# A change to a kernel

A Trainium2 kernel in Tile. Each change is traced through the code before it is run; then its result is given, and at the end why.

## The inputs

From the reference program:

~~~python
D_MODEL = 1024
BATCH = 1
SEQ = 256
DEPTH = 1
MIX_WIDTH = D_MODEL
ATT_HEADS = 8
ATT_HEAD_DIM = 64
ATT_W = ATT_HEADS * ATT_HEAD_DIM
ROPE_DIM = ATT_HEAD_DIM // 4
ROPE_THETA = 500000.0
MOBA_BLOCK = 256
MOBA_TOPK = 3
Q_BLOCK = 64
MLSTM_HEADS = 4
MLSTM_QK_DIM = 64
MLSTM_V_DIM = 128
ML_QK_W = MLSTM_HEADS * MLSTM_QK_DIM
ML_V_W = MLSTM_HEADS * MLSTM_V_DIM
MLSTM_CHUNK = 64
D_FF = 4 * D_MODEL
EPS = 1e-6
IN_SPLITS = (ATT_W, ATT_W, ATT_W, ML_QK_W, ML_QK_W, ML_V_W, ML_V_W, MLSTM_HEADS, MLSTM_HEADS)
IN_WIDTH = 3 * ATT_W + 2 * ML_QK_W + 2 * ML_V_W + 2 * MLSTM_HEADS
DEPTH_2 = 2
ATTN_HEADS = 4
HEAD_DIM = 64
ATTN_W = ATTN_HEADS * 2 * HEAD_DIM
ROT_DIM = HEAD_DIM // 4
Q_BLOCK_2 = 128
CONV_W = 512
CONV_K = 31
D_FF_2 = ((int(math.ceil(8 * D_MODEL / 3)) + 255) // 256) * 256
N_BRANCH = 2
Q_OFF = 0
K_OFF = Q_OFF + ATTN_W
V_OFF = K_OFF + ATTN_W
C_OFF = V_OFF + ATTN_W
G_OFF = C_OFF + 2 * CONV_W
N_IN = G_OFF + N_BRANCH * D_MODEL
N_MOD = 6
def setup_inputs(seed=0):
    out = dict(first_inputs(seed))
    for name, value in second_inputs(seed + 1).items():
        if name != "x":
            out[name + "_2"] = value
    return out
def setup_inputs(seed=0):
    import zlib
    import numpy as np
    out = dict(_drawn_inputs(seed))
    spreads = {}
    factors = {'b_igate': 28.357,
     'g_mlstm_out': 3.505,
     'g_mix_post': 3.405,
     'g_mlp_pre': 4.018,
     'g_mlp_post': 4.231,
     'ada_b_2': 3.423,
     'norm1_g_2': 8.0,
     'lambda_q1_2': 6.925,
     'lambda_k1_2': 5.012,
     'subln_g_2': 38.71,
     'dw_conv_b_2': 25.402,
     'conv_ln_g_2': 45.947,
     'conv_ln_b_2': 43.769,
     'norm2_g_2': 8.0,
     'final_g_2': 32.152,
     'lambda_q2_2': 2.698}
    for name, (base, spread) in spreads.items():
        noise = np.random.default_rng([zlib.crc32(name.encode()), seed]).standard_normal(out[name].shape)
        drawn = base * np.exp(spread * noise) if base else spread * noise
        out[name] = __import__('jax').numpy.asarray(drawn.astype(out[name].dtype))
    for name, factor in factors.items():
        out[name] = (out[name] * factor).astype(out[name].dtype)
    return out
~~~

## The kernel

This version passes the check below. Parts that the changes do not touch are left out, as marked.

~~~python
import math
from collections import deque
from contextlib import ExitStack
import numpy as np
import concourse.bass as bass
import concourse.tile as tile
from concourse import mybir
from concourse._compat import with_exitstack
FT = mybir.dt.float32
FR = mybir.dt.float32r
I32 = mybir.dt.int32
AF = mybir.ActivationFunctionType
OP = mybir.AluOpType
PSUM = bass.MemoryType.PSUM
D = 1024
S = 256
KC = D // 128
NL = 2
FF1 = 4096
FF2 = 2816
THETA = 500000.0
NEG = -1e30
HB, RB, XB = 9, 8, 4
SLACK = 2
HOLD0, HOLDZ, HOLDF = 8, 8, 7
CAP = 6
POOL = 0.75
QKV_TAPS, QKV_POOL = 6, 1.0
GATE_TAPS, GATE_POOL = 4, 1.0
LN_POOL = 0.75
ADA = ((6, 10, 2), (22, 43, 19), (64, 69, 1), (80, 104, 22), (138, 151, 4))
LAG = 3
PRE1, PRE2 = 3, 2
UPC, GAC = (3, 1), (3, 2)
TAIL = 5
ST = (1, 1, 4, 1)
EARLY, CHAIN, TWO = 1, 3, 0
GATES = 3
LN = (1, 2, 2)
SIG = (1, 2)
FDEL, ZDEL = 2, 3
RED, ROWD = 5, 8
ATT = (0, 1, 2, 4, 5, 6, 7)
COLS1 = dict(aq=(0, 512), ak=(512, 512), av=(1024, 512), mq=(1536, 256), mk=(1792, 256), mv=(2048, 512),
             mo=(2560, 512))
ORDER1 = ("av", "mq", "mk", "mv", "mo")
LAM0 = [0.8 - 0.6 * math.exp(-0.3 * l) for l in range(NL)]
@with_exitstack
def tile_hybrid_then_diff(ctx: ExitStack, tc: tile.TileContext, I, out: bass.AP):
    nc = tc.nc
    V, A, G, T = nc.vector, nc.scalar, nc.gpsimd, nc.tensor
    cst = ctx.enter_context(tc.tile_pool(name="cst", bufs=1))
    wp = ctx.enter_context(tc.tile_pool(name="wp", bufs=1))
    sb = ctx.enter_context(tc.tile_pool(name="sb", bufs=1))
    pp = ctx.enter_context(tc.tile_pool(name="pp", bufs=1, space=PSUM))
    ctx.enter_context(tc.manual_schedule())
    def acc_tile():
        return pp.tile([128, 512], FT, name="bank", bufs=8)
    ps_tile = acc_tile
    def sc_tile():
        return sb.tile([128, 512], FT, name="sc", bufs=3)
    def st_tile():
        return sb.tile([128, 8], FT, name="st", bufs=12)
    def xn_tile(shape=(128, 1024)):
        return sb.tile(list(shape), FT, name="xn", bufs=2)
    def row_tile(src, off=0, n=1024, name="row"):
        t = sb.tile([128, 1024], FT, name=name)
        nc.sync.dma_start(t[:, :n], bass.AP(tensor=src.tensor, offset=src.offset + off, ap=[[0, 128], [1, n]]))
        return t
    plan = []
    def w_rows(w, r0, tag):
        plan.append((tag, w[r0:r0 + 256, :].rearrange("(k p) n -> p k n", p=128), "r"))
    def w_cols(w, c0, n, tag, part=None, kind="k"):
        v = w[:, c0:c0 + n].rearrange("(k p) n -> p k n", p=128)
        plan.append((tag, v if part is None else v[:, 4 * part:4 * part + 4, :], kind))
    def w_block(w, c0, tag):
        for u in range(2):
            w_cols(w, c0, 512, tag, u)
    def w_pair(*specs):
        for u in range(2):
            for w, c0, tag in specs:
                w_cols(w, c0, 512, tag, u)
    def ada_units(layer):
        aw = I["ada_w_2"][layer]
        for vec in range(6):
            for n in range(2):
                for u in range(2):
                    c0 = vec * 1024 + n * 512
                    v = aw[u * 512:(u + 1) * 512, c0:c0 + 512]
                    yield (("ada", layer, vec, n, u), v.rearrange("(k p) n -> p k n", p=128), "a")
    def plan_ffn(ng, pre, ups, down):
        def up(g):
            for w, c0, tag in ups:
                w_cols(w, c0 + g * 256, 256, tag, kind="c" if g < UPC[0] or g >= ng - UPC[1] else "k")
        for g in range(pre, LAG):
            up(g)
        for g in range(LAG, ng):
            up(g)
            w_rows(down[0], (g - LAG) * 256, down[1])
        for g in range(ng - LAG, ng):
            w_rows(down[0], g * 256, down[1])
    w1 = I["w_in"][0]
    def plan_block1():
        w_pair((w1, 0, "aq"), (w1, 512, "ak"))
        for tag in ORDER1:
            c0, n = COLS1[tag]
            if n == 512:
                w_block(w1, c0, tag)
            else:
                w_cols(w1, c0, n, tag, kind="c")
        for r in range(4):
            w_rows(I["w_out"][0], r * 256, "out1")
        up = I["w_up"][0]
        w_cols(up, 0, 512, "up", 0)
        w_cols(up, 512, 256, "up")
        w_cols(up, 0, 512, "up", 1)
        plan_ffn(FF1 // 256, PRE1, ((up, 0, "up"),), (I["w_down"][0], "down"))
    def plan_layer(l):
        w = I["w_in_2"][l]
# ... lines 120 to 122 left out
        for j in range(8):
            w_cols(w, 2560 + j * 256, 256, "gate", kind="c" if j < GAC[0] or j >= 8 - GAC[1] else "k")
        for j in range(2):
            w_cols(I["w_attn_o_2"][l], j * 512, 512, "ao", kind="c")
# ... lines 127 to 130 left out
        wf = I["w_ffn_in_2"][l]
        w_pair((wf, 0, "fg"), (wf, FF2, "fu"))
        plan_ffn(FF2 // 256, PRE2, ((wf, 0, "fg"), (wf, FF2, "fu")), (I["w_ffn_out_2"][l], "fo"))
    plan_block1()
    for l in range(NL):
        plan_layer(l)
    at = {}
    slots = [lo + j * (hi - lo) // n for lo, hi, n in ADA for j in range(n)]
    for u, i in zip((u for l in range(NL) for u in ada_units(l)), slots, strict=True):
        at.setdefault(i, []).append(u)
    main = list(plan)
    plan.clear()
    for i, u in enumerate(main):
        plan.append(u)
        plan.extend(at.get(i, ()))
    raws = {}
    halves = {}
    rot = dict(n=0.0, pool=POOL, cap=1 << 30, slack=SLACK, busy=False)
    state = dict(dma=0, step=0, made=0, taken=0, done=0)
    labels = []
    def issue_dma():
        if state["dma"] >= 2 * len(plan):
            return
        j, h = divmod(state["dma"], 2)
        tag, v, kind = plan[j]
        a, b = v.shape[1:]
        v = v[:, :, h * (b // 2):(h + 1) * (b // 2)] if kind == "c" else v[:, h * (a // 2):(h + 1) * (a // 2), :]
        r = wp.tile([128, 1024], FT, name="raw", bufs=RB)[:, 0:v.shape[1] * v.shape[2]]
        r = r.rearrange("p (a b) -> p a b", a=v.shape[1])
        nc.sync.dma_start(r, v)
        raws[j, h] = r
        state["dma"] += 1
    def split(r, shape):
        n = shape[0] * shape[1]
        hi = wp.tile([128, 1024], FR, name="whi", bufs=HB)
        lo = wp.tile([128, 1024], FR, name="wlo", bufs=HB)
        hi = hi[:, :n].rearrange("p (a b) -> p a b", a=shape[0])
        lo = lo[:, :n].rearrange("p (a b) -> p a b", a=shape[0])
        A.activation(hi, r, AF.Copy)
        rot["n"] += rot["pool"]
        if rot["n"] >= 1.0:
            rot["n"] -= 1.0
            G.tensor_sub(lo, r, hi.bitcast(FT))
        else:
            V.tensor_sub(lo, r, hi.bitcast(FT))
        return hi, lo
    def do_step():
        j, h = divmod(state["step"], 2)
        tag, v, kind = plan[j]
        r = raws.pop((j, h))
        if kind == "a":
            ada_step(tag, r, h)
        else:
            halves[state["made"]] = split(r, (r.shape[1], r.shape[2]))
            labels.append(tag)
            state["made"] += 1
        state["step"] += 1
        issue_dma()
    def pump(most=99):
        while state["step"] < 2 * len(plan) and most > 0:
            most -= 1
            if plan[state["step"] // 2][2] != "a" and (
                    state["made"] >= min(state["done"] + HB - rot["slack"], rot["cap"])):
                break
            do_step()
    def take(tag):
        i = state["taken"]
        assert i < state["made"] and labels[i] == tag, (i, state, tag, labels[i:i + 2])
        state["taken"] = i + 1
        return halves.pop(i)
    pend = deque()
    chain = deque()
    fills = deque()
    fills2 = deque()
    bg = deque()
    delayed = []
    rate = dict(bg=4)
    def later(n, fn):
        delayed.append([n, fn])
    def step_gen(q):
        while q:
            try:
                next(q[0])
                return
            except StopIteration:
                q.popleft()
    def done():
        state["done"] += 1
        tick()
    def tick():
        for d in list(delayed):
            d[0] -= 1
            if d[0] <= 0:
                delayed.remove(d)
                d[1]()
        step_gen(fills)
        step_gen(fills2)
        if not rot["busy"]:
            step_gen(folds)
        pump()
        for _ in range(rate["bg"]):
            step_gen(bg)
    def drain_q(q):
        while q:
            step_gen(q)
    def settle(t):
        if t == 1:
            drain_q(pend)
    def mm3(o, lh, ll, rh, rl, start, stop):
        T.matmul(o, lh, rh, start=start, stop=False)
        T.matmul(o, lh, rl, start=False, stop=False)
        T.matmul(o, ll, rh, start=False, stop=stop)
    def mm_tok(o, xT, k, t, w, kk, cs, start, stop):
        ts = slice(t * 128, t * 128 + 128)
        mm3(o, xT[:, 0, k, ts], xT[:, 1, k, ts], w[0][:, kk, cs], w[1][:, kk, cs], start, stop)
    def mm_col(o, xT, k, w, kk, cs, start, stop):
        h, lo = (xT[0], xT[1]) if isinstance(xT, list) else (xT[:, 0], xT[:, 1])
        mm3(o, w[0][:, kk, cs], w[1][:, kk, cs], h[:, k, :], lo[:, k, :], start, stop)
    def a_block(tag, xT):
        acc = [acc_tile(), acc_tile()]
        for i in range(4):
            w = take(tag)
            for kk in range(2):
                k = 2 * i + kk
                for t in range(2):
                    mm_tok(acc[t], xT, k, t, w, kk, slice(0, 512), k == 0, k == 7)
            if i == 3:
                yield acc
            done()
    def pair(*tags):
        return [(tag, b, 4 * u + 2 * i, 2) for u in range(2) for b, tag in enumerate(tags) for i in range(2)]
    def a2_block(seq, xT, before, evac, hold):
        rot["slack"] = 0
        rot["cap"] = state["taken"] + hold
        while state["made"] < state["taken"] + hold:
            pump(1)
        rot["slack"] = SLACK
        ws = [take(tag) for tag, _, _, _ in seq[:hold]]
        def half(out, t, b, k0, kn, w):
            for kk in range(kn):
                k = k0 + kk
                mm_tok(out[b][:, 0:1024 // kn], xT, k, t, w, kk, slice(0, 1024 // kn), k == 0, k == 7)
        before(0)
        outs = []
        for t in range(2):
            if t == 1:
                rot["cap"] = 1 << 30
                if hold == len(seq):
                    evac(0, outs[0])
            outs.append([acc_tile(), acc_tile()])
            for q in range(hold):
                half(outs[t], t, *seq[q][1:], ws[q])
                if t == 0 and q == hold - 1 - EARLY:
                    before(1)
                if t == 1:
                    if q == len(seq) - 1:
                        evac(1, outs[1])
                    done()
        for q in range(hold, len(seq)):
            w = take(seq[q][0])
            for t in range(2):
                half(outs[t], t, *seq[q][1:], w)
                if q == len(seq) - 1:
                    evac(t, outs[t])
            done()
        rot["busy"] = False
    def b_block(tag, xT, after):
        ps = ps_tile().rearrange("p (c t) -> p c t", c=2)
        w = take(tag)
        if w[0].shape[1] == 8:
            for c in range(2):
                if c == 1:
                    w = take(tag)
                for k in range(8):
                    mm_col(ps[:, c, :], xT, k, w, k, slice(0, 128), k == 0, k == 7)
                if c == 1:
                    after(ps)
                done()
            return
        w = w, take(tag)
        for c in range(2):
            for k in range(8):
                mm_col(ps[:, c, :], xT, k, w[k // 4], k % 4, slice(c * 128, c * 128 + 128), k == 0, k == 7)
                if (c, k) == (1, 3):
                    state["done"] += 1
            if c == 0:
                tick()
        after(ps)
        done()
    def b4_half(tag, xT, after):
        ps = ps_tile().rearrange("p (c t) -> p c t", c=2)
        w = take(tag)
        for c in range(2):
            for k in range(4):
                mm_col(ps[:, c, :], xT, k, w, k, slice(c * 128, c * 128 + 128), k == 0, k == 3)
        after(ps)
        done()
    def r_half(tag, xT, k, acc, start, stop):
        w = take(tag)
        for t in range(2):
            for n in range(2):
                mm_tok(acc[t][n], xT, k, t, w, 0, slice(n * 512, n * 512 + 512), start, stop)
        done()
    def r_tail(tag, srcs, acc, fin, cap, need=None, last=False):
        rot["slack"] = 0
        pump()
        ws = [take(tag) for _ in srcs]
        rot["cap"] = state["taken"] + cap
        def mm(t, n, i):
            mm_tok(acc[t][n], srcs[i][0], srcs[i][1], t, ws[i], 0, slice(n * 512, n * 512 + 512),
                   False, i == len(ws) - 1)
        g = fin(0)
        for n in range(2):
            for i in range(len(ws)):
                if need and n == 0:
                    step_gen(fills2)
                    need(srcs[i][1])
                mm(0, n, i)
            next(g, None)
        chain.append(g)
        rot["busy"] = True
        g = fin(1)
        ahead = range(len(ws) if last else TWO)
        for i in ahead:
            mm(1, 0, i)
        if last:
            next(g, None)
        for i in range(len(ws)):
            if i == CHAIN:
                drain_q(chain)
            for n in range(1 if i in ahead else 0, 2):
                mm(1, n, i)
            if i == len(ws) - 1:
                if not last:
                    next(g, None)
                next(g, None)
                pend.append(g)
            done()
    def small(dst, src):
        nc.sync.dma_start(dst, src)
    x = [sb.tile([128, D], FT, name=f"x{t}") for t in range(2)]
    su = sb.tile([128, 4096], FT, name="T16", bufs=2)
    rows = su[:, 0:128]
    rowa = su[:, 128:256]
    lamr = su[:, 256:768].rearrange("p (l i d) -> p l i d", l=2, i=4)
    wif = su[:, 768:1056].rearrange("p (k n) -> p k n", k=8)
    crow = su[:, 1056:2080].rearrange("p (l n) -> p l n", l=2)
    row0 = su[0:8, 2080:2208]
    small(x[0], I["x"][0, 0:128, :])
    small(row0, I["g_mix_pre"].rearrange("l (j p) -> (l j) p", p=128))
    for _ in range(XB):
        issue_dma()
    small(x[1], I["x"][0, 128:256, :])
    for _ in range(XB, RB):
        issue_dma()
    ident = cst.tile([128, 128], FT, name="ident")
    G.memset(ident, 0.0)
    G.affine_select(out=ident, in_=ident, compare_op=OP.not_equal, fill=1.0, base=0,
                    pattern=[[-1, 128]], channel_multiplier=1)
    nhalf = cst.tile([128, 8], FT, name="nhalf")
    G.memset(nhalf, -0.5)
    G.memset(su[:, 0:256], 0.0)
    G.memset(wif, 0.0)
    ones = cst.tile([128, 128], FT, name="ones")
    V.memset(ones, 1.0)
    def rstd(o, ss, inv_n, eps):
        n = ss.shape[-1]
        G.tensor_scalar(ss, ss, inv_n, eps, op0=OP.mult, op1=OP.add)
        G.tensor_tensor(o, ss, nhalf[:, :n], op=OP.pow)
    def rstd2(o, st, eps):
        G.tensor_scalar(st[:, 0:1], st[:, 0:1], st[:, 1:2], eps, op0=OP.add, op1=OP.add)
        G.tensor_tensor(o, st[:, 0:1], nhalf[:, 0:1], op=OP.pow)
    def halves_of(v):
        return [v[:, n * 512:(n + 1) * 512] for n in range(2)]
    def square(t, n, xn, st):
        A.activation(halves_of(xn)[n], halves_of(x[t])[n], AF.Square, scale=1.0 / 32, accum_out=st[:, n:n + 1])
    def scale_x(t, xn, st):
        rstd2(st[:, 2:3], st, 1e-6)
        v, o = halves_of(x[t]), halves_of(xn)
        V.tensor_scalar(o[0], v[0], st[:, 2:3], None, op0=OP.mult)
        A.activation(o[1], v[1], AF.Copy, scale=st[:, 2:3])
    def pre_scale(t, ahead=0):
        st = st_tile()
        xn = xn_tile()
        for n in range(2):
            square(t, n, xn, st)
        pump(ahead)
        scale_x(t, xn, st)
        return xn
    def pre_trans(t, xn, hT, gc, bc):
        ts = slice(t * 128, (t + 1) * 128)
        for r in range(2):
# ... lines 423 to 428 left out
            for q in qs:
                for j in range(2):
                    b = bc(2 * q + j) if bc else 0.0
                    v = ps[q][:, j, :]
                    if q % 2 == 0:
                        V.tensor_scalar(v, v, gc(2 * q + j), b, op0=OP.mult, op1=OP.add)
                    else:
                        A.activation(v, v, AF.Identity, scale=gc(2 * q + j), bias=b)
            for q in qs:
                split_T(hT[:, 0, 2 * q:2 * q + 2, ts], hT[:, 1, 2 * q:2 * q + 2, ts], ps[q][:, 0:2, :])
            yield
    def run(gen):
        for _ in gen:
            pass
    def post_norm(t, acc, grow, xn, sx):
        st = st_tile()
        tmp = [sc_tile(), sc_tile()]
# ... lines 446 to 452 left out
        for n in range(2):
            V.scalar_tensor_tensor(xs[n], tmp[n], st[:, 3:4], xs[n], op0=OP.mult, op1=OP.add)
            square(t, n, xn(), sx)
    def post_gate(t, acc, grow, xn, sx):
        xs, g = halves_of(x[t]), halves_of(grow)
        for n in range(2):
            V.tensor_mul(acc[n], acc[n], g[n])
            V.tensor_add(xs[n], xs[n], acc[n])
            square(t, n, xn(), sx)
            if n == 0:
                yield
    def fin(post, t, acc, grow, gc, bc):
        st = st_tile()
        made = []
        def xn_of():
            if not made:
                made.append(xn_tile())
            return made[0]
        yield from post(t, acc, grow, xn_of, st)
        scale_x(t, made[0], st)
        yield
        yield from pre_trans(t, made[0], hT, gc, bc)
    def new_T():
        return sb.tile([128, 2, 8, 256], FR, name="T16", bufs=2)
    def split_T(dst_hi, dst_lo, full):
        A.activation(dst_hi, full, AF.Copy)
        V.tensor_sub(dst_lo, full, dst_hi.bitcast(FT))
    def scaled_T(dst_hi, dst_lo, full, g):
        A.activation(dst_hi, full, AF.Copy, scale=g)
        V.scalar_tensor_tensor(dst_lo, full, g, dst_hi.bitcast(FT), op0=OP.mult, op1=OP.subtract)
    p = ps_tile()
    T.transpose(p[:, 0:8], row0, ident[0:8, 0:8])
    col0 = cst.tile([128, 8], FT, name="col0")
# ... lines 486 to 492 left out
    posi = cst.tile([128, 2, 2], I32, name="posi")
    small(posi[:, 0, :], I["positions"].rearrange("o (t p) -> p (o t)", p=128))
    small(posi[:, 1, :], I["positions_2"].rearrange("o (t p) -> p (o t)", p=128))
    ROW = {}
# ... lines 497 to 509 left out
    bif = cst.tile([4, 2], FT, name="bif")
# ... lines 511 to 516 left out
    rc = cst.tile([128, 2, 2, 16], FT, name="rc")
    rs = cst.tile([128, 2, 2, 16], FT, name="rs")
    def rotary():
# ... lines 520 to 522 left out
        tmp = sb.tile([128, 384], FT, name="P", bufs=5)
# ... lines 524 to 533 left out
        MAGIC = 12582912.0
# ... lines 535 to 550 left out
    col = cst.tile([128, 128], FT, name="col")
    cw = cst.tile([128, 8, 32], FT, name="cw")
    cact = cst.tile([128, 8], FT, name="cact")
    sgl = cst.tile([128, 2], FT, name="sgl")
    wifh, wifl = (sb.tile([128, 384], FR, name="E", bufs=3)[:, 0:288].rearrange("p (k n) -> p k n", k=8)
                  for _ in range(2))
    nlam = cst.tile([128, 2], FT, name="nlam")
    mask = cst.tile([128, 256], FT, name="mask")
    modc = cst.tile([128, NL, 6, 8], FT, name="modc")
    def gcol(nm, j):
        return col[:, ROW[nm] + j:ROW[nm] + j + 1]
    same = cst.tile([128, 128], FT, name="same")
    quad = cst.tile([128, 32], FT, name="quad")
# ... lines 564 to 607 left out
    adab = cst.tile([128, NL, 6, 8], FT, name="adab")
    scr = nc.dram_tensor("gate_rows", (NL * 2, 1024), FT, kind="Internal").ap()
    ada = {}
    folds = deque()
    made = set()
    written = set()
    def ada_step(tag, r, h):
        _, layer, vec, n, u = tag
# ... lines 616 to 626 left out
    def fold(layer, vec, n, a):
        yield
        if n == 0:
            ada["fold"] = sb.tile([128, 32], FT, name="fold", bufs=2)
        R = ada["fold"]
        aT = sc_tile()
        V.transpose(aT, a)
        V.tensor_reduce(R[:, n * 16:(n + 1) * 16], aT.rearrange("p (b j) -> p b j", j=32),
                        axis=mybir.AxisListType.X, op=OP.add)
        if n == 1:
            later(RED, lambda: ada_reduce(layer, vec, R))
# ... lines 638 to 652 left out
    def gate_row(layer, vec):
        if rot["busy"]:
            return later(1, lambda: gate_row(layer, vec))
        p = ps_tile()
        T.transpose(p[0:8, 0:128], modc[:, layer, vec, :], ident)
        g8 = sb.tile([128, 2, 128], FT, name="y", bufs=2)[0:8, 0, :]
        V.tensor_copy(g8, p[0:8, 0:128])
        i = layer * 2 + (vec == 5)
        written.add((layer, vec))
        G.dma_start(scr[i:i + 1, :].rearrange("o (j p) -> (o j) p", p=128), g8)
    def mod(l, vec, j):
        assert (l, vec) in made
        return modc[:, l, vec, j:j + 1]
    def gate_tile(layer, vec):
        assert (layer, vec) in written
        return row_tile(scr, (layer * 2 + (vec == 5)) * 1024)
    def ab_tile(shape, dt=FT):
        return sb.tile(list(shape), dt, name="AB", bufs=4)
    def rope(r, t, s):
        X = r[:, t].rearrange("p (h d) -> p h d", d=64)
        tmp = sb.tile([128, 384], FT, name="P", bufs=5)
        ta = tmp[:, 0:128].rearrange("p (h d) -> p h d", h=8)
        tb = tmp[:, 128:256].rearrange("p (h d) -> p h d", h=8)
        G.tensor_mul(ta, X[:, :, 0:16], rc[:, s, t, None, :].to_broadcast([128, 8, 16]))
        G.tensor_mul(tb[:, :, 0:8], X[:, :, 8:16], rs[:, s, t, None, 0:8].to_broadcast([128, 8, 8]))
        G.tensor_mul(tb[:, :, 8:16], X[:, :, 0:8], rs[:, s, t, None, 8:16].to_broadcast([128, 8, 8]))
        G.tensor_add(X[:, :, 0:16], ta, tb)
    def qk_trans(qk, qkT, t):
        for a in range(2):
            p = ps_tile().rearrange("p (j t) -> p j t", j=4)
            for j in range(4):
                T.transpose(p[:, j, :], qk[a][:, t, j * 128:(j + 1) * 128], ident)
            A.activation(qkT[a][:, :, t * 128:(t + 1) * 128], p, AF.Copy)
            yield
    def scores(qkT, blk):
        pair = [ps_tile(), ps_tile()]
        for qs, ks, o in ((0, 128, 0), (128, 256, 128)):
            for ps, po in zip(pair, (0, 64)):
                T.matmul(ps[:, o:o + ks], qkT[0][po:po + 64, blk, qs:qs + 128], qkT[1][po:po + 64, blk, 0:ks],
                         start=True, stop=True)
        return pair
    def soft_exp(ps, stay):
        P = ps if stay else sb.tile([128, 384], FT, name="P", bufs=5)
        st = st_tile()
        sums = ps[:, 384:386] if stay else st[:, 2:4]
        V.tensor_tensor_reduce(P[:, 0:128], ps[:, 0:128], mask[:, 128:256], op0=OP.add, op1=OP.min,
                               scale=-0.125, scalar=3e38, accum_out=st[:, 0:1])
        V.tensor_tensor_reduce(P[:, 128:384], ps[:, 128:384], mask, op0=OP.add, op1=OP.min,
                               scale=-0.125, scalar=3e38, accum_out=st[:, 1:2])
        A.activation(P[:, 0:128], P[:, 0:128], AF.Exp, bias=st[:, 0:1], scale=-1.0, accum_out=sums[:, 0:1])
        A.activation(P[:, 128:384], P[:, 128:384], AF.Exp, bias=st[:, 1:2], scale=-1.0,
                     accum_out=sums[:, 1:2])
        return P, st, sums
    def p_trans(P):
        ps = ps_tile()
        for j in range(3):
            T.transpose(ps[:, j * 128:(j + 1) * 128], P[:, j * 128:(j + 1) * 128], ident)
        PT = sb.tile([128, 384], FT, name="P", bufs=5)
        A.activation(PT, ps[:, 0:384], AF.Copy)
        return PT
    def hid_tile():
        return ab_tile((128, 2, 2, 256), FR)
    def ffn(ng, pre, prefix, up, down_tag, fin, mid=None, last=False):
        hid = {}
        prefix(hid)
        for g in range(pre, LAG):
            hid[g] = up(g)
        acc = [[acc_tile() for _ in range(2)] for _ in range(2)]
        for g in range(LAG, ng):
            if mid and g == ng - 3:
                mid()
            hid[g] = up(g)
            if g == LAG:
                assert FDEL < 3
                drain_q(fills)
            h = hid.pop(g - LAG)
            for kk in range(2):
                r_half(down_tag, h, kk, acc, g == LAG and kk == 0, False)
        srcs = [(hid[g], kk) for g in range(ng - LAG, ng) for kk in range(2)]
        r_tail(down_tag, srcs, acc, lambda t: fin(t, acc[t]), CAP, last=last)
    def hid_from_tok(h, full, t):
        ps = ps_tile().rearrange("p (c t) -> p c t", c=4)
        for c in range(2):
            T.transpose(ps[:, c, :], full[:, c * 128:(c + 1) * 128], ident)
        ts = slice(t * 128, t * 128 + 128)
        split_T(h[:, 0, :, ts], h[:, 1, :, ts], ps[:, 0:2, :])
    qk = [ab_tile((128, 2, 512)) for _ in range(2)]
    qkT = []
    vt = sb.tile([128, 2, 512], FT, name="vt")
    gm4 = cst.tile([4, 256], FT, name="gm4")
    uc = cst.tile([128, 2, 2, 4], FT, name="uc")
    live = {}
    def mlstm_gates():
        while not set_up:
            yield
        for _ in range(GATES):
# ... lines 749 to 760 left out
        A.activation(e, e, AF.Exp, scale=-1.0)
        V.tensor_scalar(zf, zf, 0.0, None, op0=OP.min)
        yield
        V.tensor_scalar(s, e, 2.0, None, op0=OP.add)
        V.reciprocal(s, s)
        V.tensor_mul(s, s, e)
        V.tensor_mul(s2, s, s)
        V.tensor_scalar(pl, s2, 1.0 / 17, None, op0=OP.mult)
        yield
        for n in (15, 13, 11, 9, 7, 5, 3):
            V.scalar_tensor_tensor(pl, pl, 1.0 / n, s2, op0=OP.add, op1=OP.mult)
        yield
        V.scalar_tensor_tensor(pl, pl, 1.0, s, op0=OP.add, op1=OP.mult)
        V.scalar_tensor_tensor(zf, pl, -2.0, zf, op0=OP.mult, op1=OP.add)
        V.tensor_tensor_scan(b, zf, zf, 0.0, op0=OP.add, op1=OP.bypass)
        V.tensor_sub(ig, ig, b)
        V.tensor_tensor_scan(m, ig, ig, 0.0, op0=OP.max, op1=OP.max)
# ... lines 778 to 782 left out
    def before(t):
        if t == 1:
            run(pre_trans(1, xn[1], hT, lambda j: col0[:, j:j + 1], None))
    def evac(t, acc):
        for a in range(2):
            A.activation(qk[a][:, t, :], acc[a], AF.Copy)
        def gen():
            for a in range(2):
                rope(qk[a], t, 0)
                yield
        fills.append(gen())
        if t == 0:
            fills.append(setup())
    a2_block(pair("aq", "ak"), hT, before, evac, HOLD0)
    mixT = new_T()
    mixed = set()
    def need(k):
        while k not in mixed:
            assert fills or fills2
            step_gen(fills)
            step_gen(fills2)
    def attention1():
        qkT.extend(ab_tile((128, 4, 256)) for _ in range(2))
        for t in range(2):
            yield from qk_trans(qk, qkT, t)
        for i in range(11):
            while i > 2 and "av" not in ready:
                yield
            if 0 <= i - 3 < 8:
                h = i - 3
                if h % 2 == 1:
                    ps = ps_tile()
                    PT = [live.pop((h - 1, "T")), live.pop((h, "T"))]
# ... lines 816 to 824 left out
            if i < 8:
# ... lines 826 to 829 left out
                P = sb.tile([128, 384], FT, name="P", bufs=5)
# ... lines 831 to 835 left out
    mqk = sb.tile([128, 2, 2, 256], FT, name="cu")
    vone = ones[:, 0:1]
    ready = set()
    def mlstm():
        ct = ab_tile((128, 1024))
        Y = ab_tile((128, 4, 2, 128))
# ... lines 842 to 856 left out
        def decay(h):
            pm = ps_tile()
            T.matmul(pm[:, 0:256], negh[:, h, :], m, start=True, stop=True)
            E = sb.tile([128, 384], FT, name="E", bufs=3)
            V.tensor_add(E[:, 0:256], pm[:, 0:256], maskT)
            V.tensor_add(E[:, 256:384], pm[:, 128:256], maskT[:, 0:128])
            A.activation(E[:, 0:256], E[:, 0:256], AF.Exp, bias=uc[:, 0, 0, h:h + 1])
            A.activation(E[:, 256:384], E[:, 256:384], AF.Exp, bias=uc[:, 0, 1, h:h + 1])
            live[h, "E"] = E
        def weigh(h):
            if h % 2 == 0:
                live["w"] = [ps_tile(), ps_tile()]
                for cs, qs, ks in ((slice(0, 256), slice(0, 256), slice(0, 128)),
                                   (slice(256, 384), slice(128, 256), slice(128, 256))):
                    for ps, po in zip(live["w"], (0, 64)):
                        T.matmul(ps[:, cs], mqk[po:po + 64, 1, h // 2, ks], mqk[po:po + 64, 0, h // 2, qs],
                                 start=True, stop=True)
            E = live[h, "E"]
            V.scalar_tensor_tensor(E, live["w"][h % 2][:, 0:384], 0.125, E, op0=OP.mult, op1=OP.mult)
        def read(h):
            E = live.pop((h, "E"))
# ... lines 878 to 896 left out
        def scale(h):
            po, st = live.pop((h, "y"))
            for t in range(2):
                A.activation(Y[:, h, t, :], po[:, t, 0:128], AF.Copy, scale=st[:, 6 + t:7 + t])
        def gate(h):
            V.tensor_mul(Y[:, h], Y[:, h], gm[:, :, h * 128:(h + 1) * 128])
        def put(h):
            ps = ps_tile()
            for t in range(2):
                T.transpose(ps[:, t * 128:(t + 1) * 128], Y[:, h, t, :], ident)
            scaled_T(mixT[:, 0, 4 + h, :], mixT[:, 1, 4 + h, :], ps[:, 0:256], gcol("go", h))
            mixed.add(4 + h)
        i = gated = placed = 0
        while placed < 4:
            if placed < gated:
                put(placed)
                placed += 1
            if gated < i - 3 and "mo" in ready:
                gate(gated)
                gated += 1
            if i < 7 and (i < 2 or "mv" in ready):
                for lag, fn in ((3, scale), (2, read), (1, weigh), (0, decay)):
                    if 0 <= i - lag < 4:
# ... lines 920 to 923 left out
    for tag in ORDER1:
        if tag in ("mq", "mk"):
            b_block(tag, hT, lambda ps, a=("mq", "mk").index(tag): A.activation(mqk[:, a], ps, AF.Copy))
            if tag == "mk":
                later(1, lambda: fills2.append(mlstm()))
            continue
        if tag == "mv":
# ... lines 931 to 933 left out
        for acc in a_block(tag, hT):
            for t in range(2):
                if tag == "av":
                    A.activation(vt[:, t, :], acc[t], AF.Copy)
                elif tag == "mv":
                    A.activation(v1[:, t], acc[t].rearrange("p (h d) -> p h d", h=4), AF.Copy)
                else:
                    A.activation(gm[:, t, :], acc[t], AF.Sigmoid)
            ready.add(tag)
    gmix = row_tile(I["g_mix_post"])
    acc = [[acc_tile() for _ in range(2)] for _ in range(2)]
    for k in range(8 - TAIL):
        need(k)
        r_half("out1", mixT, k, acc, k == 0, False)
    hT = new_T()
    mlp_c = (lambda j: gcol("g_mlp_pre", j), None)
    r_tail("out1", [(mixT, k) for k in range(8 - TAIL, 8)], acc,
           lambda t: fin(post_norm, t, acc[t], gmix, *mlp_c), CAP, need)
    gmlp = row_tile(I["g_mlp_post"])
    def prefix1(hid):
        for g in range(PRE1):
            hid[g] = hid_tile()
        def evac(t, outs):
            fl = []
            for o in (outs[0], outs[1][:, 0:256]):
                r = sc_tile()
                n = o.shape[1]
                A.activation(r[:, 0:n], o, AF.Relu)
                V.tensor_mul(r[:, 0:n], r[:, 0:n], o)
                fl.append(r)
            def gen():
                for g in range(PRE1):
                    hid_from_tok(hid[g], fl[g // 2][:, g % 2 * 256:], t)
                    yield
            later(FDEL, lambda: fills.append(gen()))
        a2_block([("up", 0, 0, 2), ("up", 0, 2, 2), ("up", 1, 0, 4), ("up", 1, 4, 4), ("up", 0, 4, 2), ("up", 0, 6, 2)],
                 hT, settle, evac, 6)
    def up1(g):
        h = hid_tile()
        def ev(ps):
            r = sc_tile().rearrange("p (c t) -> p c t", c=2)
            A.activation(r, ps, AF.Relu)
            V.tensor_mul(ps, r, ps)
            split_T(h[:, 0], h[:, 1], ps)
        b_block("up", hT, ev)
        return h
    def to_layer(l, fin):
        gc = lambda j: mod(l, 1, j)
        bc = lambda j: mod(l, 0, j)
        return lambda t, acc: fin(t, acc, gc, bc)
    def end_mlp(t, acc, gc, bc):
        nonlocal hT
        if t == 0:
            hT = new_T()
        yield from fin(post_norm, t, acc, gmlp, gc, bc)
    ffn(FF1 // 256, PRE1, prefix1, up1, "down", to_layer(0, end_mlp))
    for l in range(NL):
        cu = sb.tile([128, 4, 286], FT, name="cu")
        G.memset(cu[:, :, 0:30], 0.0)
        attended = []
        uT = []
        def evac(t, acc):
            sg = sc_tile()
            A.activation(sg, acc[1], AF.Sigmoid)
            V.tensor_mul(sg, acc[0], sg)
            def gen():
                p = ps_tile().rearrange("p (j t) -> p j t", j=4)
                for j in range(4):
                    T.transpose(p[:, j, :], sg[:, j * 128:(j + 1) * 128], ident)
                A.activation(cu[:, :, 30 + t * 128:158 + t * 128], p, AF.Copy)
                if t == 1:
                    bg.append(conv())
                yield
            later(ZDEL, lambda: fills.append(gen()))
        def conv():
            sums = [v.rearrange("p (j t) -> p j t", j=2)[:, j, :] for v in (acc_tile(), acc_tile()) for j in range(2)]
            for j in range(4):
                V.tensor_scalar(sums[j], cu[:, j, 0:256], cw[:, l * 4 + j, 0:1], gcol("cb", l * 4 + j),
                                op0=OP.mult, op1=OP.add)
                yield
            ca = xn_tile((128, 4, 256))
            for k in range(1, 31):
                for j in range(4):
                    V.scalar_tensor_tensor(ca[:, j, :] if k == 30 else sums[j], cu[:, j, k:k + 256],
                                           cw[:, l * 4 + j, k:k + 1], sums[j], op0=OP.mult, op1=OP.add)
                    yield
            rate["bg"] = 1
            rot["pool"] = LN_POOL
            s3 = xn_tile((128, 4, 256))
            for _ in range(LN[0]):
                yield
            p = ps_tile()
            for j in range(4):
                T.matmul(p[:, 0:256], ones, ca[:, j, :], start=(j == 0), stop=(j == 3))
            V.scalar_tensor_tensor(ca, p[:, None, 0:256].to_broadcast([128, 4, 256]), -1.0 / 512, ca,
                                   op0=OP.mult, op1=OP.add)
            sq = cu[:, :, 0:256]
            for j in range(2):
# ... lines 1032 to 1039 left out
            st = st_tile()
            V.tensor_scalar(st[:, 0:2], p[:, 0:2], 1e-5, None, op0=OP.add)
            G.tensor_tensor(st[:, 2:4], st[:, 0:2], nhalf[:, 0:2], op=OP.pow)
            dg = s3[:, 3, :]
            for t in range(2):
                A.activation(dg[:, t * 128:(t + 1) * 128], ident, AF.Copy, scale=st[:, 2 + t:3 + t])
            for _ in range(LN[2]):
                yield
            while not attended:
                yield
            p = ps_tile()
# ... lines 1051 to 1068 left out
        vt = sb.tile([128, 2, 512], FT, name="vt")
# ... lines 1070 to 1076 left out
        def attention2():
# ... lines 1078 to 1081 left out
            def score(h, c):
                if c == 1:
                    live["s"] = scores(qkT, h)
                live[h, c] = soft_exp(live["s"][c], c == 0)
                if c == 1:
                    _, st, sums = live[h, c]
                    V.reciprocal(st[:, 4:6], sums)
            def combine(h):
                E0, s0, sums = live.pop((h, 0))
                P1, s1, _ = live.pop((h, 1))
                V.scalar_tensor_tensor(s1[:, 6:8], s1[:, 4:6], nlam[:, l:l + 1], sums, op0=OP.mult, op1=OP.mult)
                A.activation(s0[:, 4:6], sums, AF.Square, scale=1e-5 ** 0.5)
                for q, cs in ((0, slice(0, 128)), (1, slice(128, 384))):
                    V.scalar_tensor_tensor(P1[:, cs], P1[:, cs], s1[:, 6 + q:7 + q], E0[:, cs],
                                           op0=OP.mult, op1=OP.add)
                live[h, "P"] = P1, s0
            def turn(h):
                P, st = live.pop((h, "P"))
                live[h, "T"] = p_trans(P), st
            def read(h):
# ... lines 1102 to 1108 left out
                y = sb.tile([128, 2, 128], FT, name="y", bufs=2)
# ... lines 1110 to 1115 left out
            def scale(h):
                y, ps, st = live[h, "y"]
                for t in range(2):
                    A.activation(y[:, t, :], ps[:, t * 128:(t + 1) * 128], AF.Copy, scale=st[:, 2 + t:3 + t])
            def put(h):
                y = live.pop((h, "y"))[0]
                ps = ps_tile()
                for t in range(2):
                    T.transpose(ps[:, t * 128:(t + 1) * 128], y[:, t, :], ident)
                scaled_T(oT[0][:, h, :], oT[1][:, h, :], ps[:, 0:256], sgl[:, l:l + 1])
            steps = (lambda h: score(h, 1), lambda h: score(h, 0), combine, turn, read, scale, put)
            for i in range(ATT[-1] + 7):
                for e, fn in sorted(zip(ATT, steps), key=lambda s: -s[0]):
                    h, odd = divmod(i - e, 2)
                    if not odd and 0 <= h < 4:
                        fn(h)
                yield
            attended.append(1)
        fills.append(attention2())
        for acc in a_block("v", hT):
# ... lines 1136 to 1138 left out
        gt = sb.tile([128, 16, 256], FT, name="T16", bufs=2)
        rate["bg"] = min(rate["bg"], GATE_TAPS)
        rot["pool"] = GATE_POOL
        for j in range(8):
            b_block("gate", hT, lambda ps, j=j: A.activation(gt[:, 2 * j:2 * j + 2, :], ps, AF.Copy))
        drain_q(fills)
        def sig(j):
            A.activation(gt[:, 4 * j:4 * j + 4, :], gt[:, 4 * j:4 * j + 4, :], AF.Sigmoid)
        sig(0)
        sig(1)
        for j in range(4):
            if j in SIG:
                sig(2 + SIG.index(j))
            b4_half("ao", oT, lambda ps, j=j: V.tensor_mul(gt[:, 2 * j:2 * j + 2, :], gt[:, 2 * j:2 * j + 2, :], ps))
        drain_q(bg)
        rot["pool"] = POOL
        mixT = new_T()
        g1 = gate_tile(l, 2)
        def co(ps, j):
            V.tensor_mul(ps, gt[:, 8 + 2 * j:10 + 2 * j, :], ps)
            V.tensor_add(ps, gt[:, 2 * j:2 * j + 2, :], ps)
            split_T(mixT[:, 0, 2 * j:2 * j + 2, :], mixT[:, 1, 2 * j:2 * j + 2, :], ps)
        for j in range(4):
            b4_half("co", uT, lambda ps, j=j: co(ps, j))
        acc = [[acc_tile() for _ in range(2)] for _ in range(2)]
        for k in range(8 - TAIL):
            r_half("out2", mixT, k, acc, k == 0, False)
        hT = new_T()
        r_tail("out2", [(mixT, k) for k in range(8 - TAIL, 8)], acc,
               lambda t: fin(post_gate, t, acc[t], g1, lambda j: mod(l, 4, j), lambda j: mod(l, 3, j)), CAP)
        gfin = row_tile(I["final_g_2"], name="vt") if l == NL - 1 else None
        g2 = []
        def prefix2(hid):
            for g in range(PRE2):
                hid[g] = hid_tile()
            def evac(t, outs):
                r = sc_tile()
                A.activation(r, outs[0], AF.Silu)
                V.tensor_mul(r, r, outs[1])
                def gen():
                    for g in range(PRE2):
                        hid_from_tok(hid[g], r[:, g * 256:], t)
                        yield
                later(FDEL, lambda: fills.append(gen()))
            a2_block(pair("fg", "fu"), hT, settle, evac, HOLDF)
        def up2(g):
            h = hid_tile()
            sg = []
            def ev_g(ps):
                s = sc_tile().rearrange("p (c t) -> p c t", c=2)
                A.activation(s, ps, AF.Silu)
                sg.append(s)
            def ev_u(ps):
                V.tensor_mul(ps, sg[0], ps)
                split_T(h[:, 0], h[:, 1], ps)
            b_block("fg", hT, ev_g)
            b_block("fu", hT, ev_u)
            return h
        def end_layer(t, acc, gc, bc):
            nonlocal hT
            if t == 0:
                hT = new_T()
            yield from fin(post_gate, t, acc, g2[0], gc, bc)
        def end_all(t, acc):
            st = st_tile()
            o = xn_tile()
            yield from post_gate(t, acc, g2[0], lambda: o, st)
            rstd2(st[:, 2:3], st, 1e-6)
            for n, (v, u, g) in enumerate(zip(halves_of(x[t]), halves_of(o), halves_of(gfin))):
                V.scalar_tensor_tensor(u, v, st[:, 2:3], g, op0=OP.mult, op1=OP.mult)
                nc.sync.dma_start(out[0, t * 128:(t + 1) * 128, n * 512:(n + 1) * 512], u)
            yield
        ffn(FF2 // 256, PRE2, prefix2, up2, "fo", end_all if l == NL - 1 else to_layer(l + 1, end_layer),
            lambda: g2.append(gate_tile(l, 5)), l == NL - 1)
_INS = ["x", "positions", "g_mix_pre", "w_in", "b_igate", "b_fgate", "g_mlstm_out", "w_out", "g_mix_post",
        "g_mlp_pre", "w_up", "w_down", "g_mlp_post", "c_2", "positions_2", "ada_w_2", "ada_b_2", "norm1_g_2",
        "w_in_2", "lambda_q1_2", "lambda_k1_2", "lambda_q2_2", "lambda_k2_2", "subln_g_2", "w_attn_o_2",
        "dw_conv_w_2", "dw_conv_b_2", "conv_ln_g_2", "conv_ln_b_2", "w_conv_o_2", "w_out_2", "norm2_g_2",
        "w_ffn_in_2", "w_ffn_out_2", "final_g_2"]
def kernel(**inputs):
    import concourse.bacc as _bacc
    import concourse.tile as _tile
    from concourse.bass_utils import run_bass_kernel_spmd as _run
    nc = _bacc.Bacc("TRN2", target_bir_lowering=False, num_devices=1)
    arrays, aps = {}, {}
    for name in _INS:
        a = np.ascontiguousarray(inputs[name])
        arrays[f"in_{name}_dram"] = a
        aps[name] = nc.dram_tensor(f"in_{name}_dram", a.shape, mybir.dt.from_np(a.dtype),
                                   kind="ExternalInput").ap()
    o = nc.dram_tensor("out_0_dram", (1, S, D), FT, kind="ExternalOutput").ap()
# ... lines 1230 to 1234 left out
~~~

## The check

Each version is built for the chip and then run in the instruction-level simulator with its race detector on. The run must end, and the outputs must be finite and agree with the reference within bounds. A version can fail by a data race, a semaphore race, a deadlock, NaN or inf, wrong values, a read of memory that it has not written, or a refusal by the build. The simulator fills memory that was never written with NaN and refuses most reads of bytes that still belong to an earlier tile. Tile gives a tile its slot at its first write; tiles of one tag take their slots in the order in which the code first writes them, while other ready work may be reordered; a deadlock over slots is found when the kernel is built. The race detector takes semaphore waits and drains, with what follows from them, as order. Queue order serves between TensorE's matmuls and transposes, except in the row-tile case below; on another engine it does not order a compute instruction's write after an earlier compute instruction's read, whatever the distance. It also counts as data races, when nothing orders them, two engines on one PSUM bank and 32-partition quadrant, reads included; two matmuls from different row tiles of one tiling mode into one bank and quadrant; and two Pool instructions in which different Q7 cores both read or both write the same 16 partitions, the cores being counted from each operand's start partition. A wait on an engine's compute instruction covers its earlier compute instructions. Most reads of SBUF or PSUM bytes last written under another tensor's name are refused, padding included.

## Change 1, to the kernel above

~~~diff
--- before.py
+++ after.py
@@ -20,7 +20,7 @@
 FF2 = 2816
 THETA = 500000.0
 NEG = -1e30
-HB, RB, XB = 9, 8, 4
+HB, RB, FB, XB = 11, 26, 8, 4
 SLACK = 2
 HOLD0, HOLDZ, HOLDF = 8, 8, 7
 CAP = 6
@@ -34,7 +34,8 @@
 UPC, GAC = (3, 1), (3, 2)
 TAIL = 5
 ST = (1, 1, 4, 1)
-EARLY, CHAIN, TWO = 1, 3, 0
+EARLY = 1
+NORM_AT, GATE_AT = 4, 3
 GATES = 3
 LN = (1, 2, 2)
 SIG = (1, 2)
@@ -145,7 +146,7 @@
         plan.extend(at.get(i, ()))
     raws = {}
     halves = {}
-    rot = dict(n=0.0, pool=POOL, cap=1 << 30, slack=SLACK, busy=False)
+    rot = dict(n=0.0, pool=POOL, cap=1 << 30, slack=SLACK, busy=False, share=POOL)
     state = dict(dma=0, step=0, made=0, taken=0, done=0)
     labels = []
     def issue_dma():
@@ -155,17 +156,15 @@
         tag, v, kind = plan[j]
         a, b = v.shape[1:]
         v = v[:, :, h * (b // 2):(h + 1) * (b // 2)] if kind == "c" else v[:, h * (a // 2):(h + 1) * (a // 2), :]
-        r = wp.tile([128, 1024], FT, name="raw", bufs=RB)[:, 0:v.shape[1] * v.shape[2]]
+        r = wp.tile([128, 1024], FT, name="w", bufs=RB)[:, 0:v.shape[1] * v.shape[2]]
         r = r.rearrange("p (a b) -> p a b", a=v.shape[1])
         nc.sync.dma_start(r, v)
         raws[j, h] = r
         state["dma"] += 1
     def split(r, shape):
         n = shape[0] * shape[1]
-        hi = wp.tile([128, 1024], FR, name="whi", bufs=HB)
-        lo = wp.tile([128, 1024], FR, name="wlo", bufs=HB)
-        hi = hi[:, :n].rearrange("p (a b) -> p a b", a=shape[0])
-        lo = lo[:, :n].rearrange("p (a b) -> p a b", a=shape[0])
+        hi, lo = (wp.tile([128, 1024], FR, name="w", bufs=RB)[:, :n].rearrange("p (a b) -> p a b", a=shape[0])
+                  for _ in range(2))
         A.activation(hi, r, AF.Copy)
         rot["n"] += rot["pool"]
         if rot["n"] >= 1.0:
@@ -185,7 +184,11 @@
             labels.append(tag)
             state["made"] += 1
         state["step"] += 1
-        issue_dma()
+        refill()
+    def refill():
+        while (state["dma"] < 2 * len(plan)
+               and state["dma"] - state["step"] + 2 * (state["made"] - state["done"]) + 2 < RB):
+            issue_dma()
     def pump(most=99):
         while state["step"] < 2 * len(plan) and most > 0:
             most -= 1
@@ -216,6 +219,7 @@
                 q.popleft()
     def done():
         state["done"] += 1
+        refill()
         tick()
     def tick():
         for d in list(delayed):
@@ -265,6 +269,7 @@
         while state["made"] < state["taken"] + hold:
             pump(1)
         rot["slack"] = SLACK
+        rot["pool"] = rot["share"]
         ws = [take(tag) for tag, _, _, _ in seq[:hold]]
         def half(out, t, b, k0, kn, w):
             for kk in range(kn):
@@ -331,11 +336,11 @@
             for n in range(2):
                 mm_tok(acc[t][n], xT, k, t, w, 0, slice(n * 512, n * 512 + 512), start, stop)
         done()
-    def r_tail(tag, srcs, acc, fin, cap, need=None, last=False):
+    def r_tail(tag, srcs, acc, fin, at, need=None, last=False):
         rot["slack"] = 0
         pump()
         ws = [take(tag) for _ in srcs]
-        rot["cap"] = state["taken"] + cap
+        rot["cap"] = state["made"]
         def mm(t, n, i):
             mm_tok(acc[t][n], srcs[i][0], srcs[i][1], t, ws[i], 0, slice(n * 512, n * 512 + 512),
                    False, i == len(ws) - 1)
@@ -350,14 +355,17 @@
         chain.append(g)
         rot["busy"] = True
         g = fin(1)
-        ahead = range(len(ws) if last else TWO)
+        ahead = range(len(ws) if last else 0)
         for i in ahead:
             mm(1, 0, i)
         if last:
             next(g, None)
         for i in range(len(ws)):
-            if i == CHAIN:
+            if i == at:
                 drain_q(chain)
+                rot["cap"] = state["taken"] + CAP
+                rot["share"], rot["pool"] = rot["pool"], 0.0
+                pump()
             for n in range(1 if i in ahead else 0, 2):
                 mm(1, n, i)
             if i == len(ws) - 1:
@@ -381,7 +389,7 @@
     for _ in range(XB):
         issue_dma()
     small(x[1], I["x"][0, 128:256, :])
-    for _ in range(XB, RB):
+    for _ in range(XB, FB):
         issue_dma()
     ident = cst.tile([128, 128], FT, name="ident")
     G.memset(ident, 0.0)
@@ -712,7 +720,7 @@
         return PT
     def hid_tile():
         return ab_tile((128, 2, 2, 256), FR)
-    def ffn(ng, pre, prefix, up, down_tag, fin, mid=None, last=False):
+    def ffn(ng, pre, prefix, up, down_tag, fin, at, mid=None, last=False):
         hid = {}
         prefix(hid)
         for g in range(pre, LAG):
@@ -729,7 +737,7 @@
             for kk in range(2):
                 r_half(down_tag, h, kk, acc, g == LAG and kk == 0, False)
         srcs = [(hid[g], kk) for g in range(ng - LAG, ng) for kk in range(2)]
-        r_tail(down_tag, srcs, acc, lambda t: fin(t, acc[t]), CAP, last=last)
+        r_tail(down_tag, srcs, acc, lambda t: fin(t, acc[t]), at, last=last)
     def hid_from_tok(h, full, t):
         ps = ps_tile().rearrange("p (c t) -> p c t", c=4)
         for c in range(2):
@@ -948,7 +956,7 @@
     hT = new_T()
     mlp_c = (lambda j: gcol("g_mlp_pre", j), None)
     r_tail("out1", [(mixT, k) for k in range(8 - TAIL, 8)], acc,
-           lambda t: fin(post_norm, t, acc[t], gmix, *mlp_c), CAP, need)
+           lambda t: fin(post_norm, t, acc[t], gmix, *mlp_c), NORM_AT, need)
     gmlp = row_tile(I["g_mlp_post"])
     def prefix1(hid):
         for g in range(PRE1):
@@ -986,7 +994,7 @@
         if t == 0:
             hT = new_T()
         yield from fin(post_norm, t, acc, gmlp, gc, bc)
-    ffn(FF1 // 256, PRE1, prefix1, up1, "down", to_layer(0, end_mlp))
+    ffn(FF1 // 256, PRE1, prefix1, up1, "down", to_layer(0, end_mlp), NORM_AT)
     for l in range(NL):
         cu = sb.tile([128, 4, 286], FT, name="cu")
         G.memset(cu[:, :, 0:30], 0.0)
@@ -1165,7 +1173,7 @@
             r_half("out2", mixT, k, acc, k == 0, False)
         hT = new_T()
         r_tail("out2", [(mixT, k) for k in range(8 - TAIL, 8)], acc,
-               lambda t: fin(post_gate, t, acc[t], g1, lambda j: mod(l, 4, j), lambda j: mod(l, 3, j)), CAP)
+               lambda t: fin(post_gate, t, acc[t], g1, lambda j: mod(l, 4, j), lambda j: mod(l, 3, j)), GATE_AT)
         gfin = row_tile(I["final_g_2"], name="vt") if l == NL - 1 else None
         g2 = []
         def prefix2(hid):
@@ -1208,7 +1216,7 @@
                 V.scalar_tensor_tensor(u, v, st[:, 2:3], g, op0=OP.mult, op1=OP.mult)
                 nc.sync.dma_start(out[0, t * 128:(t + 1) * 128, n * 512:(n + 1) * 512], u)
             yield
-        ffn(FF2 // 256, PRE2, prefix2, up2, "fo", end_all if l == NL - 1 else to_layer(l + 1, end_layer),
+        ffn(FF2 // 256, PRE2, prefix2, up2, "fo", end_all if l == NL - 1 else to_layer(l + 1, end_layer), GATE_AT,
             lambda: g2.append(gate_tile(l, 5)), l == NL - 1)
 _INS = ["x", "positions", "g_mix_pre", "w_in", "b_igate", "b_fgate", "g_mlstm_out", "w_out", "g_mix_post",
         "g_mlp_pre", "w_up", "w_down", "g_mlp_post", "c_2", "positions_2", "ada_w_2", "ada_b_2", "norm1_g_2",
~~~

### Trace

1. The diff, hunk by hunk.
- Constants: `HB` 9→11, `RB` 8→26, new `FB=8`; `CHAIN`, `TWO` go, `NORM_AT=4`, `GATE_AT=3` come.
- `rot` gains `share=POOL`.
- `issue_dma`: raw tiles move to tag "w" with bufs=26.
- `split`: hi and lo tiles move to the same tag "w", as FR; raw is FT.
- `do_step` calls `refill()`, which issues DMAs while dma − step + 2(made − done) + 2 < 26.
- `done()` calls `refill()` before `tick()`.
- `a2_block` restores `rot["pool"]` from `share`.
- `r_tail`: cap becomes `state["made"]` until i == at; then the chain drains, cap = taken + CAP, pool becomes 0.0, and `pump()` runs.
- Initial DMA loop runs to `FB`; the `r_tail` and `ffn` callers pass `at`.

2. SBUF space. Before: raw 8 + whi 9 + wlo 9 = 26 tiles of [128,1024] fp32, 4 KiB each, 104 KiB. After: 26 tiles under "w", 104 KiB. FR is 4 bytes, so the slot size is equal. No growth.

3. Does the shared tag deadlock? Tiles of one tag take slots in first-write order. Raw: written by DMA; hi: by ACT; lo: by Pool or DVE. If slots rotate, an allocation takes the slot of the tile 26 allocations earlier; if they come from a free pool, any released one. Live tiles at a point: raws outstanding dma − step, and two per half made and not done. Immediately before `split`, live = (dma − step) + 2(made − done), and hi and lo need two more. `refill` issues only if that sum + 2 < 26, so after issue the sum + 2 ≤ 26. Thus when `split` comes next, sum ≤ 24 and hi and lo fit with the raw still held.

4. Is the sum kept by a split? In `do_step`, after `split` made rises by 1, and step rises by 1: sum changes by −1 + 2 = +1. So sum could reach 25 after a split from 24, with 25+2 = 27 > 26. The next `split` without a `done` would then need 27 live slots. Does `pump` prevent this? Its guard is made < min(done + HB − slack, cap). With HB=11 and slack 0, made − done reaches 11 at most: 22 slots, plus raws.

5. Try real numbers. Start: dma = 8, step = 0, sum 8. Each split consumes a raw; `refill` then tops the sum up while sum + 2 < 26, that is to 24. After the first split: made=1, step=1, raws 7, sum 9; `refill` issues until sum=24, raws 22. Second split: needs 24 + 2 = 26 slots, fits; after it raw released, sum = 25 (raws 21, halves 2). `refill` does nothing. Third split, made − done = 2, no `done`: live 25 + 2 = 27 > 26.

6. Does that deadlock? The release of a slot depends on accessors of an earlier tile. The third split's hi takes slot 26; its lo needs another. What can free one? The raw of this split is read by both the hi activation and the lo subtract, so it stays held until lo is written. The other raws held are all read only by later steps. The halves 0 and 1 are read by matmuls in `a2_block`, which are traced after the hold loop `while state["made"] < state["taken"] + hold: pump(1)`. The build allocates at first write in scheduling order. Under `tc.manual_schedule()` the meaning for order is not printed, but dataflow matters: matmuls of half 0 need only half 0 and hT.

7. So is the wait resolvable? Lo of half 2 waits for some release. Candidate: half 0's hi and lo, freed when its matmuls are done. In `a2_block`, hold = 8: `before(0)`, then `half` for t=0 over q 0..7, then t=1 over q 0..7. Half 0's last reader is t=1's matmul with q=0, which under `tc.manual_schedule()` follows t=0's matmuls with q=1..7 on the TensorE queue, needing halves 1..7. Halves 2..7 need slots. All eight halves must therefore live at once: 16 slots, fine if raws are few, but the raws have taken 22. So a cycle: half 2's lo waits on half 0, whose last reader waits behind half 2's matmul.

8. Is the first-write order as counted? Does the pump before `a2_block` in printed code run splits earlier? `pre_scale` calls `pump(ahead)`; whichever caller, the pump is the same. `refill` is in `do_step`, called in trace order, so the DMA writes for raws 8..22 are traced right after split 1. Slots follow first-write order, so these raws precede half 1's hi and lo. The issuing loop runs whole in one `refill`. Recount it: condition dma − step + 2(made − done) + 2 < 26; dma=8, step=1, made=1: 7+2+2 = 11 <26, issues; stops when dma − 1 + 4 = 26, dma = 23. Raws held = 22, halves 2 tiles, 24. Confirmed.

9. Second split: hi → 25th, lo → 26th; raw 1 released after both; 25 live. `refill`: 23−2+4+2 = 27, not < 26. Third split: hi → 26th slot, lo → nothing free. Raw 2 cannot be released before its lo subtract. Could a kind "a" step free a raw? `ada_step` frees raws, but the first slots of `ADA` begin at plan index 6, `(6, 10, 2)`; steps of plan 0..5 are 12 splits first, in order.

10. Check that raws 0 and 1 are indeed released: total tiles first-written by then: raws 23, halves 0..2 six, total 29; dead raws 0, 1: 27 live. 27 > 26. Are all sizes counted the same? Smaller raw uses `[:, 0:…]` of the same 1024 tile, one slot each. The first plan units are `w_pair` with n=512: v is 4×512, halves by a: 2×512 = 1024. Yes.

11. Is `done` able to rise between? `made` must reach `taken + 8` in `a2_block` before `take`; `done()` is called inside `half` loops only with t == 1. So at least splits 0..7 occur with done=0. The left-out lines between cannot take a half: the first `take` printed is in `a2_block` with `pair("aq","ak")`, and asserts labels in order, so the first unit taken must be "aq".

12. Other places. `rot["cap"]=state["made"]` in `r_tail` stops splits until i == at; `at` 4 or 3 is within len(ws) of 5 or 6, so the cap is always lifted. `rot["pool"]=0.0` sends lo to DVE, legal. `share` is set before each later `a2_block`; layer starts use `a2_block` too (HOLDZ, lines left out). PSUM is not touched by the change beyond order.

13. Forecast: slot demand of 27 against 26 in the third split, with the only releases behind the waiting write; the builder should report a deadlock over slots. The riskiest doubt is whether left-out setup lines alter step 7; they cannot raise `done`. The forecast is deadlock.

Verdict before the run: it deadlocks (chance of passing: 7 in 100).

### Result

The version deadlocked.

~~~text
DeadlockException: Deadlock detected!
Tile w_182 (needed by I-184, InstTensorTensor from kernel.py::172) is waiting for a slot of tag 'w' (without tag= or offset=, a tile's tag is its name) of pool 'wp' (bufs=26); all of that tag's slots are held by w_111, w_112, w_115, w_117, w_119, w_121, w_123, w_125, w_127, w_129, w_131, w_133, w_135, w_137, w_139, w_141, w_143, w_149, w_150, w_181, w_78, w_80, w_83, w_85, w_87, w_89.
If the tiles on a line above must be live at the same time, raise bufs= for their tag or give some of them another tag.
  line 1238, in kernel: with _tile.TileContext(nc) as tc:
~~~

## Trying a fix

Step 5 found it: w_182 is the third split's lo, w_181 its hi, w_111, w_112, w_149 and w_150 the two halves before, and the other 21 holders raws. Because a split adds one live tile, `refill` must reserve for every split that `HB` permits.

~~~diff
--- before.py
+++ after.py
@@ -188,5 +188,5 @@
     def refill():
         while (state["dma"] < 2 * len(plan)
-               and state["dma"] - state["step"] + 2 * (state["made"] - state["done"]) + 2 < RB):
+               and state["dma"] - state["step"] + state["made"] - state["done"] + HB + 1 < RB):
             issue_dma()
     def pump(most=99):
~~~

Raws plus unfinished halves stay at most 14, and a split keeps that sum. At most 10 halves precede a split, so it needs at most 14 + 10 + 2 = 26 slots. With 11 halves, 3 raws remain available. SBUF is unchanged. The main risk is a hidden fault: `HB` 11 lets `ada_step` run earlier, perhaps before left-out setup lines have written its inputs, and `r_tail` now drains later. Chance of passing: 77 in 100.

The patched version passed the check.

The pass confirms that reserving for every split `HB` allows removes the deadlock that the build reported, though the patched version was not run on a chip. The patch gives up some of change 1's prefetch depth: at most 14 raws are outstanding, where change 1 reached 22. A lower `HB` would leave more. The risk named above, "`r_tail` now drains later", holds only at `NORM_AT`; `GATE_AT` equals the old `CHAIN`, 3. Its early `ada_step` worry guessed at left-out setup lines.

## Why change 1 failed

A prefetch into a tag shared with the converted copies must leave room for every conversion that can come before a finished half is released, not only for the coming one. Here `a2_block` needs eight splits before it gives up the first half. The rule comes from the code's slot count: a split takes two slots and gives back one, and `pump` bounds the unfinished halves but does not count the raws. Before the change, `raw`, `whi` and `wlo` had separate tags and one load was issued per step, so loads could not take a split's slots.

On a chip. The build stops while the instructions are being ordered, so no program exists and nothing reaches a chip.

The trace in hindsight. The forecast was right, and steps 5, 7 and 8 decided it, with the slot count of step 9.

One count is false. Step 9's "steps of plan 0..5 are 12 splits first" is short: ada units are added after main unit 6, so 14 splits precede the first one. The conclusion stands.

Step 11 argued past left-out lines that nothing raises `done` earlier; the result agrees. The later places of step 12 were first put to the simulator in the patched version, which passed with them in place.

To carry over. When loads and their converted copies are merged under one tag, follow the occupancy over several conversions with no release between them. If each conversion takes two slots and frees one, a prefetch guard that reserves room for one conversion is not enough where the next can come before any converted copy is released.
